# A change to a kernel

A Trainium2 kernel in raw Bass. Each change is traced through the code before it is run; then its result is given, and at the end why.

## The inputs

From the reference program:

~~~python
D_MODEL = 1024
BATCH = 1
SEQ = 512
DEPTH = 2
CTX_LEN = 256
GRID_W = 64
D_MIX = D_MODEL
D_CONV = D_MIX // 2
CONV_WIDTH = 31
H_MLSTM = 4
D_MLSTM = D_MIX - D_CONV
HD_MLSTM = D_MLSTM // H_MLSTM
MLSTM_CHUNK = 64
N_GATES = 4
EVEN_IN = 2 * D_CONV + 4 * D_MLSTM + N_GATES * H_MLSTM
D_POOL = D_MIX // 4
POOL_WINDOWS = (2, 4, 8, 16)
POOL_GROUP = D_POOL // len(POOL_WINDOWS)
HEAD_DIM = 128
N_Q_HEADS = (D_MIX - D_POOL) // HEAD_DIM
N_KV_HEADS = 2
Q_PER_KV = N_Q_HEADS // N_KV_HEADS
D_Q = N_Q_HEADS * HEAD_DIM
D_KV = N_KV_HEADS * HEAD_DIM
ODD_IN = D_POOL + D_Q + 2 * D_KV
Q_BLOCK = 128
ROPE_THETA = 10000.0
D_FF = 256 * ((8 * D_MODEL // 3 + 255) // 256)
FFN_CONV_WIDTH = 3
N_EVEN = (DEPTH + 1) // 2
N_ODD = DEPTH // 2
EPS = 1e-6
ADA_STD = 0.5
kernel_name = 'hybrid_conv_mlstm_pool_gqa_dit_block'
~~~

The reference program's inputs, by name, type and shape:

~~~text
x: float32 [1, 512, 1024]
c: float32 [1, 1024]
ctx: float32 [1, 256, 1024]
c_ctx: float32 [1024]
ada_w: float32 [2, 1024, 6144]
ada_b: float32 [2, 6144]
mix_pre_g: float32 [2, 1024]
mix_post_g: float32 [2, 1024]
ffn_pre_g: float32 [2, 1024]
ffn_post_g: float32 [2, 1024]
ffn_w_in: float32 [2, 1024, 5632]
ffn_conv_w: float32 [2, 3, 2816]
ffn_w_out: float32 [2, 2816, 1024]
even_w_in: float32 [1, 1024, 3088]
even_w_out: float32 [1, 1024, 1024]
conv_dw_w: float32 [1, 31, 512]
conv_ln_g: float32 [1, 512]
conv_ln_b: float32 [1, 512]
mlstm_gate_b: float32 [1, 4, 4]
mlstm_norm_g: float32 [1, 512]
odd_w_in: float32 [1, 1024, 1536]
odd_w_out: float32 [1, 1024, 1024]
pool_w: float32 [1, 4, 64, 64]
pool_scale: float32 [1, 256]
q_norm_g: float32 [1, 128]
k_norm_g: float32 [1, 128]
~~~

## The kernel

This version passes the check below. Parts that the changes do not touch are left out, as marked.

~~~python
from collections import namedtuple
from contextlib import ExitStack
import numpy as np
import concourse.bass as bass
from concourse import mybir
F32 = mybir.dt.float32
F32R = mybir.dt.float32r
ALU = mybir.AluOpType
ACT = mybir.ActivationFunctionType
AX = mybir.AxisListType
P = 128
D = 1024
# ... lines 13 to 15 left out
T = LAT + CTX
NT = T // P
NL = LAT // P
# ... lines 19 to 27 left out
N_Q, N_KV = 6, 2
# ... lines 29 to 41 left out
class Steps:
    def __init__(self, eng, sem):
        self.eng, self.sem, self.count, self.reg, self.per, self.first = eng, sem, 0, None, 0, 0
    def done(self, ins):
        self.count += 1
        ins.then_inc(self.sem, 1)
        return self.value()
    def value(self):
        return self.count if self.reg is None else self.reg * self.per + self.count
    def wait(self, value=None):
        self.eng.wait_ge(self.sem, self.value() if value is None else value)
# ... lines 53 to 120 left out
ITEMS += [("X", h - 1, 0) if q == "X" else ("S", h, q) for h in range(1, HEADS) for q in (0, 1, 2, 3, 4, 5, "X")]
PAIRS = {"out0": (2, 0, 1, 3), "out1": (1, 2, 0, 3)}
def build(nc, a, out):
# ... lines 124 to 126 left out
    with ctx:
        used = {}
        def sem(name):
            if name not in used:
                used[name] = ctx.enter_context(nc.semaphore(name))
            return used[name]
# ... lines 133 to 167 left out
        ADA = at[0]
# ... lines 169 to 238 left out
        ptile = place("ptile", [P, 2, T], offset=A0 + 68480)
        pT = place("pT", [P, 2, T], offset=A0 + 74624)
        q_lo = place("q_lo", [P, 8, LAT], F32R, offset=A0)
        k_lo = place("k_lo", [P, N_KV, T], F32R, offset=A0 + 16384)
        q_hi = [place(f"q_hi{q}", [P, LAT], F32R, offset=W_EDGE + 2048 * q if q < 4 else A0 + 34304 + 2048 * (q - 4))
                for q in range(N_Q)]
        k_hi = place("k_hi", [P, N_KV, T], F32R, offset=ADA + 9216)
        acol = place("acol", [P, 36], offset=ADA)
        arow = place("arow", [P, 24, 4], offset=ADA + 256)
        minus = place("minus", [P, 24], offset=ADA + 640)
        acc = ctx.enter_context(nc.psum_tensor("acc", [P, 2, 2, 2 * 512], F32))
# ... lines 250 to 261 left out
        h_ready, h0_ready = sem("h_ready"), sem("h0_ready")
# ... lines 263 to 367 left out
        def _(sp):
# ... lines 369 to 448 left out
            for l in range(2):
# ... lines 450 to 478 left out
                for g, off, count, chunks in SEGMENTS[l]:
# ... lines 480 to 497 left out
                    elif ahead:
# ... lines 499 to 629 left out
        def token_products(pe, name, lhs, ready, freed=None, amid=None, begun=False):
# ... lines 631 to 634 left out
            for a in range(2):
                if a and t.edge:
                    for j in range(nt):
# ... lines 638 to 640 left out
                        elif j >= 2:
# ... lines 642 to 684 left out
        def _(pe):
# ... lines 686 to 810 left out
            for z, (kind, hd, q) in enumerate(ITEMS):
# ... lines 812 to 820 left out
                elif not z:
# ... lines 822 to 887 left out
            def head_sums(first_tile, end_tile, to):
                for m in range(first_tile, end_tile):
                    pe.wait_ge(sem("asq_ready"), m + 1)
                    tiles, first = (NL, NL * (m % 2)) if m < N_Q else (NT, NT * (m - N_Q))
# ... lines 892 to 907 left out
            def heads_23():
                pe.wait_ge(sem("rot_taken"), 1)
                pe.wait_ge(sem("sums_taken"), 1)
                head_sums(2, 4, bank(own, 0, 1))
                rotated(1, other)
            def heads_45():
                psum_free(pe, U["vin"])
                pe.wait_ge(sem("rot_taken"), 2)
                head_sums(4, 6, bank(other, 0, 0))
                rotated(2, other)
            product(pe, U["in1"] + 2, G["in1"] + 4, h, always, segs=SEGS[LAT], amid=heads_01)
            product(pe, U["in1"] + 3, G["in1"] + 6, h, always, segs=SEGS[LAT], amid=heads_23)
            tile_wait("down02", 2)
            pe.wait_ge(sem("sums_taken"), 2)
            product(pe, U["kin"], G["kin"], h, always, amid=heads_45)
            def scores(n):
                hd, i = divmod(n, NL)
                if n >= 2:
                    pe.wait_ge(sem("score_exp"), n - 1)
                if not i:
                    pe.wait_ge(sem("query_low"), hd + 1)
                    pe.wait_ge(sem("qk_ready"), hd // 3 + 1)
                c = slice(i * P, (i + 1) * P)
                for q, (w, x_) in enumerate(((q_hi[hd][:, c], k_hi), (q_hi[hd][:, c], k_lo), (q_lo[:, 2 + hd, c], k_hi))):
                    for t0, t1 in SEGS[T]:
                        last = nc.tensor.matmul(acc[:, 0, n % 2, t0:t1], w, x_[:, hd // 3, t0:t1], start=(q == 0), stop=(q == 2))
                last.then_inc(sem("score_full"), 1)
            u, n = U["vin"], G["vin"]
            psum_free(pe, u)
            pe.wait_ge(low, n + 6)
            pe.wait_ge(sem("sums_taken"), 3)
            for j in range(NT):
                if j == 2:
                    pe.wait_ge(sem("rot_taken"), 3)
                c = slice((j % 4) * 256, (j % 4) * 256 + 256)
                for k in range(KD):
                    slot = (n + k // 4) % 4
                    for q, (w, x) in enumerate(((w_hi, h_hi), (w_hi, h_lo), (w_lo, h_hi))):
                        last = nc.tensor.matmul(acc[:, u % 2, j // 4, c], x[:, k, j * P:(j + 1) * P], w[:, slot, k % 4, :],
                                                start=(k == 0 and q == 0), stop=(k == KD - 1 and q == 2))
                if j == 3:
                    last.then_inc(sem("v_tiles"), 1)
                if j == NT - 1:
                    last.then_inc(unit_done, 1)
                if j == 0:
                    psum_free(pe, U["att"])
                    pe.wait_ge(sem("pooled"), 1)
                    for m in range(2):
                        last = nc.tensor.matmul(bank(own, m, 0), poolw[:, m, :], pu[:, m, 8:8 + LAT], start=True, stop=True)
                    last.then_inc(sem("pool_full"), 1)
                    pe.wait_ge(sem("rot_taken"), 3)
                    head_sums(N_Q, N_Q + 1, bank(other, 1, 1))
                if j == 1:
                    head_sums(N_Q + 1, N_Q + 2, bank(other, 1, 1))
                    rotated(3, own)
                if j == 3:
                    pe.wait_ge(sem("pool_taken"), 1)
                    pe.wait_ge(sem("rot_taken"), 4)
                    pe.wait_ge(sem("kdiag_ready"), 2)
                    for m in range(2):
                        for t0, t1 in SEGS[T]:
                            last = nc.tensor.matmul(acc[:, own, m, t0:t1], ones[:, :], adiag[:, m, t0:t1], start=True, stop=True)
                    last.then_inc(sem("kb_full"), 1)
                if j == 4:
                    pe.wait_ge(sem("v_taken"), 1)
                    scores(0)
            u = U["att"]
            psum_free(pe, u + 1)
            scores(1)
            def values(n):
                hd, i = divmod(n, NL)
                pe.wait_ge(sem("pT_ready"), n + 1)
                if hd >= 2 and i == 0:
                    pe.wait_ge(h_ready, HEADS + hd - 1)
                c = (hd % 2) * 512 + i * P
                for j in range(NT):
                    last = nc.tensor.matmul(acc[:, 1, 1, c:c + P], v1[:, j, (hd // 3) * HD:(hd // 3 + 1) * HD],
                                            pT[:, n % 2, j * P:(j + 1) * P], start=(j == 0), stop=(j == NT - 1))
                if n < N_Q * NL - 1:
                    last.then_inc(sem("pv_done"), 1)
# ... lines 988 to 993 stand in the diff
                    last = token_step(pe, "out1", h, 0, 0, j)
# ... lines 995 to 1010 stand in the diff
            values(N_Q * NL - 1)
            token_products(pe, "out1", h, lambda k: pe.wait_ge(h_ready, HEADS + k - 1) if k >= 2 else pe.wait_ge(sem("pool_low"), 1),
                           begun=True)
            ffn(1, "out1", LAT)
        @block.scalar
        def _(act):
            sa = Steps(act, sem("act_step"))
            mods_flat = mods[:, :, :, :, :].rearrange("p l c k s -> p l (c k) s")
            def take_high(n, i=0):
                if n >= N_GRANULES:
                    return
                act.wait_ge(raw_full[n % 2], loaded(n, i))
                dst = w_of(n)[0]
                nc.scalar.activation(dst, raw[:, n % 2], ACT.Copy).then_inc(high, 1)
            def unit_high(n, i=0):
                take_high(n, i)
                take_high(n + 1, i)
            def take_ada(l, u, c, i=0):
                bias = (vec0, vec1)[l]
                nv = len(c.vectors)
                for q in range(4):
                    t = 4 * c.cols + q + 4 * c.per_cols * i
                    at_ = 1008 + nv * q
                    dst = mods_flat[:, l, bass.ds(t, 1), :] if nv == 2 else mods_flat[:, l, bass.ds(t, 1), c.vectors[0]]
                    src = acc[:, u % 2, 0, at_:at_ + nv]
                    last = nc.scalar.activation(dst, src.unsqueeze(1) if nv == 2 else src, ACT.Identity, bias=bias[:, bass.ds(t, 1)])
                last.then_inc(ada_out, 1)
            def x_squares(j, q, dst):
                if q:
                    act.wait_ge(sem("x_square"), q)
                nc.scalar.activation(dst, x[:, j, :], ACT.Square, scale=1.0 / 32, accum_out=xsq[:, j:j + 1]
                                     ).then_inc(sem("x_square"), 1)
                act.wait_ge(sem("x_square"), q + 1)
                nc.scalar.activation(xroot[:, 0, j:j + 1], xsq[:, j:j + 1], ACT.Sqrt, bias=eps[:, 0:1]).then_inc(x_root, 1)
            def tile_half(name, j, l, comp):
                q = TOK[name].chain + j
                s_ = stream(j)
                act.wait_ge(turned, q + 1)
                if j >= 2:
                    act.wait_ge(h_tile, q - 1)
                for k in range(4, KD):
                    last = nc.scalar.activation(tb[j % 2][:, k, :], turned_bank(name, j, k), ACT.Identity,
                                                bias=mods[:, l, comp, k, s_:s_ + 1], scale=mods[:, l, comp + 1, k, s_:s_ + 1])
                last.then_inc(t_other, 1)
            def tile_high(name, j):
                act.wait_ge(t_ready, KD + TOK[name].chain + j + 1)
                act.wait_ge(t_other, TOK[name].chain + j + 1)
                nc.scalar.activation(h_hi[:, :, j * P:(j + 1) * P], tb[j % 2][:, :, :], ACT.Copy).then_inc(t_high, 1)
            def y_squares(name, a, j):
                t = TOK[name]
                if name[:3] == "out":
                    tiles_full(act, name, a, j)
                    src = tile_bank(name, a, j)
                else:
                    tile_taken(act, name, a, j)
                    src = y[:, j, 512 * a:512 * a + 512]
                q = t.squares + a * t.nt + j
                if q:
                    act.wait_ge(y_square, q)
                nc.scalar.activation(junk[:, :], src, ACT.Square, scale=1.0 / 32, accum_out=ysq[:, j, a:a + 1]
                                     ).then_inc(y_square, 1)
            def token_part(name, a):
                t, n = TOK[name], G[name]
                for g in range(t.half):
                    granule_used(act, name, a * t.half + g)
                    take_high(n + a * t.half + g + 4)
            def edge(name, l, comp):
                t, n = TOK[name], G[name]
                nt, half, on = t.nt, t.half, name != "down12"
                behind = 1 if name[:3] == "out" else 2
                for g in range(name == "out0", half - 1):
                    granule_used(act, name, g)
                    take_high(n + g + 4)
                for j in range(nt):
                    y_squares(name, 0, j)
                granule_used(act, name, half - 1)
                take_high(n + half + 3)
                if on:
                    take_high(n + half + 4)
                nc.scalar.activation(mark[:, 5:6], eps[:, 0:1], ACT.Sqrt)
# ... lines 1091 to 1216 left out
            sa.wait()
            sa.done(nc.scalar.activation(rows[0:8, 1, :], rows[0:8, 1, :], ACT.Exp, scale=-1.0))
            sa.wait()
# ... lines 1220 to 1284 left out
            def conv_high(t):
                sa.wait()
# ... lines 1287 to 1377 left out
            def square_heads(first_tile, end_tile):
                for m in range(first_tile, end_tile):
                    if m >= 2:
                        act.wait_ge(sem("asq_used"), m - 1)
                    src, tokens = (inb[:, 2 + m, :], LAT) if m < N_Q else (kT[:, m - N_Q, :], T)
# ... lines 1383 to 1415 left out
            square_heads(N_Q, N_Q + N_KV)
# ... lines 1417 to 1431 left out
            def head_high(hd):
                if hd < N_Q - 1:
                    act.wait_ge(sem("pv_done"), NL * (hd + 1))
# ... lines 1435 to 1438 left out
            for n in range(N_Q * NL):
                hd, i_ = divmod(n, NL)
                act.wait_ge(sem("score_max"), n + 1)
                nc.scalar.activation(arow[:, n, 1:2], arow[:, n, 0:1], ACT.Copy, scale=minus[:, n:n + 1]).then_inc(sem("score_bias"), 1)
                act.wait_ge(sem("score_bias"), n + 1)
                if n >= 2:
                    act.wait_ge(sem("pT_full"), n - 1)
                nc.scalar.activation(ptile[:, n % 2, :], acc[:, 0, n % 2, 0:T], ACT.Exp, bias=arow[:, n, 1:2],
                                     scale=acol[:, n:n + 1], accum_out=arow[:, n, 2:3]).then_inc(sem("score_exp"), 1)
# ... lines 1448 to 1452 left out
                elif n == 1:
# ... lines 1454 to 1456 left out
            head_high(N_Q - 1)
# ... lines 1458 to 1460 left out
        def _(dve):
# ... lines 1462 to 1465 left out
            def ada_sums(c, of, i=0, first=0, end=KD):
# ... lines 1467 to 1469 left out
                for k in range(first, end):
                    if k % 2 == 0:
                        dve.wait_ge(ada_full[k // 2], 16 * (seq + 1) + 16 * c.per_seq * i)
                    for e, x_ in enumerate(c.vectors):
# ... lines 1474 to 1476 left out
                        else:
                            if k % 2 == 0:
                                dve.wait_ge(ada_used, used(k - 1))
                            else:
                                sd.wait(sd.value() - (nv - 1))
# ... lines 1482 to 1503 left out
            def x_normed(j, q):
                dve.wait_ge(x_root, q + 1)
                sd.done(nc.vector.reciprocal(xroot[:, 1, j:j + 1], xroot[:, 0, j:j + 1]))
                sd.wait()
# ... lines 1508 to 1522 left out
            def summed(name, g, a, j):
# ... lines 1524 to 1531 left out
                elif g:
# ... lines 1533 to 1569 left out
            def edge(name, l, comp, rows_in):
# ... lines 1571 to 1601 left out
                def added(j):
# ... lines 1603 to 1608 left out
                    sd.done(nc.vector.reciprocal(yroot[:, 1, j:j + 1], yroot[:, 0, j:j + 1]))
                    sd.wait()
# ... lines 1611 to 1618 left out
                def last_added(j):
# ... lines 1620 to 1635 left out
                    sd.done(nc.vector.reciprocal(yroot[:, 1, j:j + 1], yroot[:, 0, j:j + 1]))
                    sd.wait()
# ... lines 1638 to 1701 left out
            def ada_1_sums(e):
                o = 2 + e
                dve.wait_ge(ada0_in[o], 16)
                for k in range(KD):
                    for x_ in range(2):
# ... lines 1707 to 1709 left out
                        else:
                            sd.wait(sd.value() - 1)
# ... lines 1712 to 1716 left out
            def first_mods(p):
# ... lines 1718 to 1721 left out
                elif p == 1:
# ... lines 1723 to 1731 left out
                else:
                    sd.done(ins)
                    sd.wait()
# ... lines 1735 to 1774 left out
            def conv_pair(t, lows):
                dve.wait_ge(sem("sig_used"), t // 2 + 1)
                sd.wait()
                for w in range(TAPS):
# ... lines 1779 to 1782 left out
                    for t_ in (t, t + 1):
# ... lines 1784 to 1787 left out
                        else:
                            sd.wait(sd.value() - 1)
                            sd.done(nc.vector.scalar_tensor_tensor(dst, src, tap, dst, ALU.mult, ALU.add))
                sd.wait()
# ... lines 1792 to 1803 left out
            sd.wait()
            def scan(dst, src, op, other):
                sd.done(nc.vector.tensor_tensor_scan(dst[0][:, con], src[0][:, con], src[0][:, con], 0.0, op, other))
                back = sd.done(nc.vector.tensor_tensor_scan(dst[1][:, ::-1], src[1][:, ::-1], src[1][:, ::-1], 0.0, op, other))
                sd.wait(back)
                sd.done(nc.vector.tensor_tensor_scan(dst[0][:, lat], src[0][:, lat], src[0][:, lat],
                                                     dst[0][:, T - 1:T], op, other))
                sd.wait()
# ... lines 1812 to 1815 left out
            sd.wait()
# ... lines 1817 to 1819 left out
            sd.wait()
# ... lines 1821 to 1833 left out
            for t in range(1, 4):
                sd.wait()
# ... lines 1836 to 1842 left out
            def conv_inverse(c):
                dve.wait_ge(sem("ln_rooted"), 1)
                sd.done(nc.vector.reciprocal(ln_root[:, c:c + 256], ln_root[:, c:c + 256]))
            def conv_normed(t):
                sd.wait()
# ... lines 1848 to 1857 left out
            def head_low(hd):
                dve.wait_ge(sem("mix_high"), hd + 1)
                vt(h_lo[:, 4 + hd, :], merged[hd][:, :], h_hi[:, 4 + hd, :].bitcast(F32), ALU.subtract).then_inc(h_ready, 1)
# ... lines 1861 to 1876 left out
            def forward_sums(hd):
# ... lines 1878 to 1888 left out
                sd.wait()
# ... lines 1890 to 1892 left out
                sd.wait()
                sd.done(nc.vector.reciprocal(den[:, 1], den[:, 1]))
                sd.wait()
# ... lines 1896 to 1907 left out
            def head_inverse(hd):
                dve.wait_ge(sem("hss_ready"), hd + 1)
                sd.done(nc.vector.tensor_scalar(hss[:, 1, :], hss[:, 0, :], 1.0 / HD, EPS, ALU.mult, ALU.add))
                sd.wait()
                nc.vector.reciprocal(hss[:, 1, :], hss[:, 1, :]).then_inc(sem("hss_recip"), 1)
# ... lines 1913 to 1923 left out
            for z, (kind, hd, q) in enumerate(ITEMS):
                dve.wait_ge(sem("slot_full"), z + 1)
                if kind == "X":
# ... lines 1927 to 1937 left out
                if q == 1 and hd >= 2:
                    head_low(hd - 2)
# ... lines 1940 to 1954 left out
            head_low(last - 1)
# ... lines 1956 to 1970 left out
            head_low(last)
# ... lines 1972 to 1977 left out
            def ffn(l, tokens):
# ... lines 1979 to 1982 left out
                for g, off, count, chunks in SEGMENTS[l]:
                    tile, pair = sum(FFN_GROUPS[:g]) + 2 * off, FT // 2 * l + sum(FFN_GROUPS[:g]) // 2 + off
                    with turns(dve, count) as i:
# ... lines 1986 to 1994 left out
                        for w in range(3):
                            for m in range(2):
                                c = ffn_cw[:, l, bass.ds(2 * i + (w * FT + tile + m), 1)]
                                if w:
                                    sd.wait(sd.value() - 1)
# ... lines 2000 to 2040 left out
            sd.wait()
            psum_read(dve, U["in1"])
            sd.done(nc.vector.tensor_copy(pu[:, :, 8:8 + LAT], inb[:, 0:2, :]))
            sd.wait()
            sd.done(vt(ps2[:, :, 1:PW], pu[:, :, 0:PW - 1], pu[:, :, 1:PW], ALU.add))
            sd.wait()
# ... lines 2047 to 2053 left out
            def rotary(v, s_, m):
                dve.wait_ge(sem("rot_full"), v + 1)
                if not m and v:
                    dve.wait_ge(sem("query_turned"), 2 * v)
                x_ = inb[:, 2 + 2 * v + m, :] if v < 3 else kT[:, m, 0:LAT]
                g = vec1[:, 82 + v // 3:83 + v // 3]
                ins = vt(rt1[:, m, :], bank(s_, m, 1), rope[:, 1, :], ALU.mult)
                sd.done(nc.vector.scalar_tensor_tensor(x_, x_, g, rope[:, 0, :], ALU.mult, ALU.mult))
                if m:
                    ins.then_inc(sem("rot_taken"), 1)
                    dve.wait_ge(sem("rot_taken"), v + 1)
                else:
                    ins.then_inc(sem("rot_half"), 1)
                    dve.wait_ge(sem("rot_half"), v + 1)
                sd.wait()
                ins = vt(x_, x_, rt1[:, m, :], ALU.add)
                if v < 3:
                    ins.then_inc(sem("query_turned"), 1)
                else:
                    sd.done(ins)
            def query_low(q):
                dve.wait_ge(sem("query_high"), q + 1)
                vt(q_lo[:, 2 + q, :], inb[:, 2 + q, :], q_hi[q][:, :].bitcast(F32), ALU.subtract).then_inc(sem("query_low"), 1)
            def queries_low(v):
                query_low(2 * v)
                query_low(2 * v + 1)
            def key_low(m):
                dve.wait_ge(sem("keys_high"), m + 1)
                vt(k_lo[:, m, :], kT[:, m, :], k_hi[:, m, :].bitcast(F32), ALU.subtract).then_inc(sem("qk_ready"), 1)
            dve.wait_ge(sem("tab_in"), 16 * 6)
            head_means(1, bank(other, 0, 1), slice(0, 8))
            rotary(0, own, 0)
            rotary(0, own, 1)
            unit_low(n + 8)
            sd.wait()
            sd.done(vt(ps2[0:64, 0, c8], ps2[0:64, 0, c8], icnt[0:64, 0, :], ALU.mult))
            sd.done(vt(ps2[64:128, 0, c8], ps4[64:128, 0, c8], icnt[64:128, 0, :], ALU.mult))
            sd.done(vt(ps2[:, 1, 4:PW - 3], ps4[:, 1, 2:PW - 5], ps4[:, 1, 6:PW - 1], ALU.add))
            head_means(2, bank(own, 0, 1), slice(8, 16))
            rotary(1, other, 0)
            rotary(1, other, 1)
            unit_low(n + 10)
            queries_low(0)
            sd.wait()
            sd.done(vt(ps4[:, 1, c8], ps2[:, 1, 4:4 + LAT], ps2[:, 1, 12:12 + LAT], ALU.add))
            sd.wait()
            sd.done(vt(ps4[64:128, 1, c8], ps4[64:128, 1, c8], icnt[64:128, 1, :], ALU.mult))
            sd.done(vt(ps4[0:64, 1, c8], ps2[0:64, 1, c8], icnt[0:64, 1, :], ALU.mult))
            sd.wait()
            vt(pu[:, 0, c8], ps2[:, 0, c8], pu[:, 0, c8], ALU.subtract)
            vt(pu[:, 1, c8], ps4[:, 1, c8], pu[:, 1, c8], ALU.subtract).then_inc(sem("pooled"), 1)
            head_means(3, bank(other, 0, 0), slice(16, 24))
            rotary(2, other, 0)
            rotary(2, other, 1)
            queries_low(1)
            dve.wait_ge(sem("pool_full"), 1)
            for m in range(2):
                last = nc.vector.tensor_scalar(ps2[:, m, 0:LAT], bank(own, m, 0), vec1[:, 80 + m:81 + m], None, ALU.mult)
            last.then_inc(sem("pool_taken"), 1)
            queries_low(2)
            head_means(4, bank(other, 1, 1), slice(NL * N_Q, 36))
            dve.wait_ge(sem("sums_taken"), 4)
            nc.vector.reciprocal(acol[:, :], acol[:, :]).then_inc(recip, 1)
            rotary(3, own, 0)
            dve.wait_ge(root, 1)
            for m in range(2):
                c = NL * N_Q + NT * m
                vt(adiag[:, m, :].rearrange("p (j t) -> p j t", t=P), ident[:, :].unsqueeze(1).to_broadcast([P, NT, P]),
                   acol[:, c:c + NT].unsqueeze(2).to_broadcast([P, NT, P]), ALU.mult).then_inc(
                       sem("kdiag_ready"), 1)
            rotary(3, own, 1)
            sd.done(nc.vector.tensor_scalar(kT[:, :, LAT:T], kT[:, :, LAT:T], vec1[:, 83:84], None, ALU.mult))
            sd.done(nc.vector.tensor_scalar(minus[:, :], acol[:, 0:NL * N_Q], -scale, None, ALU.mult))
            sd.done(nc.vector.tensor_scalar(acol[:, 0:NL * N_Q], acol[:, 0:NL * N_Q], scale, None, ALU.mult))
            unit_low(n + 12)
            sd.wait()
            dve.wait_ge(sem("kb_full"), 1)
            for m in range(N_KV):
                vt(kT[:, m, :], kT[:, m, :], acc[:, own, m, 0:T], ALU.mult).then_inc(sem("keys_scaled"), 1)
            key_low(0)
            key_low(1)
            def head_low(hd):
                dve.wait_ge(sem("o_high"), hd + 1)
# ... lines 2137 to 2159 stand in the diff
            head_low(N_Q - 1)
            dve.wait_ge(h_ready, HEADS + N_Q)
            nc.vector.tensor_copy(mark[:, 7:8], ident[:, 0:1]).then_inc(set_free[0], 1)
            nc.vector.tensor_copy(mark[:, 8:9], ident[:, 0:1]).then_inc(set_free[1], 1)
            edge("out1", 1, 3, 80)
            ffn(1, LAT)
            edge("down12", 1, 0, 96)
        @block.gpsimd
        def _(pool):
            nc.gpsimd.memset(mark[:, 9:10], 0.0).then_inc(low, 4)
            nc.gpsimd.memset(mark[:, 10:11], 0.0).then_inc(ada_used, 4)
            pool.wait_ge(h0_ready, KD)
            for first, end in ((0, U_LAT), (U_LAT + LAT, U_CTX), (U_CTX + CTX, U_LEN)):
                ins = nc.gpsimd.memset(conv_u[:, :, first:end], 0.0)
            ins.then_inc(sem("conv_zero"), 1)
            pool.wait_ge(unit_done, U["turned"] + 1)
            pool.wait_ge(sem("m_out"), 32)
            nc.gpsimd.memset(v_tok[:, :, :, HD:VW], 1.0).then_inc(sem("v_ones"), 1)
            for kind, hd, q in ITEMS:
                if kind == "S":
                    s_tile = ORDER[q]
                    for e, (d, t0, t1) in STEPS[q]:
                        if t0 <= s_tile * P < t1:
                            pool.wait_ge(sem("e_ready"), 16 * hd + e + 1)
                            block_ = probs[e % 4][:, s_tile * P - t0:s_tile * P - t0 + P]
                            sign = -1 if d else 1
                            nc.gpsimd.affine_select(out=block_, in_=block_, compare_op=ALU.is_ge, fill=0.0, base=0,
                                                    pattern=[[sign, P]], channel_multiplier=-sign).then_inc(sem("e_masked"), 1)
_INS = ("x", "c", "ctx", "c_ctx", "ada_w", "ada_b", "mix_pre_g", "mix_post_g", "ffn_pre_g", "ffn_post_g", "ffn_w_in",
        "ffn_conv_w", "ffn_w_out", "even_w_in", "even_w_out", "conv_dw_w", "conv_ln_g", "conv_ln_b", "mlstm_gate_b",
        "mlstm_norm_g", "odd_w_in", "odd_w_out", "pool_w", "pool_scale", "q_norm_g", "k_norm_g")
def constants():
    freq = HD // 4
    inv = (10000.0 ** (-np.arange(freq, dtype=np.float32) / np.float32(freq))).astype(np.float32)
    t = np.arange(LAT)
    row, col = (t // 64).astype(np.float32), (t % 64).astype(np.float32)
    angle = np.concatenate([row[:, None] * inv, col[:, None] * inv], axis=-1).astype(np.float32)
    of_pair = np.arange(HD) // 2
    rope = np.stack([np.cos(angle)[:, of_pair].T, np.sin(angle)[:, of_pair].T]).astype(np.float32)
    rotate = np.zeros((P, P), np.float32)
    even = np.arange(0, P, 2)
    rotate[even + 1, even] = -1.0
    rotate[even, even + 1] = 1.0
    count = np.zeros((2, P, LAT), np.float32)
    for g, w in enumerate(WINDOWS):
        n = np.clip(t + w // 2, 0, LAT) - np.clip(t - w // 2, 0, LAT)
        count[g // 2, 64 * (g % 2):64 * (g % 2) + 64] = 1.0 / n
    return {"identity": np.eye(P, dtype=np.float32), "rope": rope, "rotate": rotate, "pool_count": count}
def kernel(**inputs):
    import concourse.bacc as bacc
    from concourse.bass_utils import run_bass_kernel_spmd
    nc = bacc.Bacc("TRN2", target_bir_lowering=False, num_devices=1, dynamic_dma_scratch_size=1024)
    arrays, a = {}, {}
    for name, x in [(n, inputs[n]) for n in _INS] + list(constants().items()):
        x = np.ascontiguousarray(x)
        arrays[f"in_{name}"] = x
        a[name] = nc.dram_tensor(f"in_{name}", x.shape, mybir.dt.from_np(x.dtype), kind="ExternalInput").ap()
    out = nc.dram_tensor("out_x", (1, LAT, D), F32, kind="ExternalOutput").ap()
    build(nc, a, out)
    r = run_bass_kernel_spmd(nc, [arrays], core_ids=[0])
    return r.results[0]["out_x"]
~~~

## The check

Each version is built for the chip and then run in the instruction-level simulator with its race detector on. The run must end, and the outputs must be finite and agree with the reference within bounds. A version can fail by a data race, a semaphore race, a deadlock, NaN or inf, wrong values, a read of memory that it has not written, or a refusal by the build. The simulator fills memory that was never written with NaN and refuses most reads of bytes that still belong to an earlier tile.

## Change 1, to the kernel above

~~~diff
--- before.py
+++ after.py
@@ -988,6 +988,7 @@
                 else:
                     last.then_inc(unit_done, 2)
             def first_out(n):
+                pe.wait_ge(sem("score_exp"), n + 1)
                 pe.wait_ge(low, G["out1"] + 5)
                 pe.wait_ge(h_ready, HEADS + 2)
                 for j in (n % 2, n % 2 + 2):
@@ -995,16 +996,16 @@
                 if n == N_Q * NL - 1:
                     last.then_inc(part_used, 1)
             for n in range(N_Q * NL):
+                if n + 2 < N_Q * NL:
+                    scores(n + 2)
+                elif n == N_Q * NL - 2:
+                    first_out(n)
                 pe.wait_ge(sem("pn_ready"), n + 1)
                 if n >= 1:
                     pe.wait_ge(sem("pT_ready"), n)
                 for j in range(NT):
                     last = transpose(acc[:, 1, 0, j * P:(j + 1) * P], ptile[:, n % 2, j * P:(j + 1) * P])
                 last.then_inc(sem("pT_full"), 1)
-                if n + 2 < N_Q * NL:
-                    scores(n + 2)
-                elif n == N_Q * NL - 2:
-                    first_out(n)
                 if n:
                     values(n - 1)
             first_out(N_Q * NL - 1)
@@ -2137,23 +2138,28 @@
                 c = (hd % 2) * 512
                 vt(h_lo[:, 2 + hd, 0:LAT], acc[:, 1, 1, c:c + 512], h_hi[:, 2 + hd, 0:LAT].bitcast(F32), ALU.subtract
                    ).then_inc(h_ready, 1)
-            for n in range(N_Q * NL + 1):
-                if n < N_Q * NL:
-                    dve.wait_ge(sem("score_full"), n + 1)
-                    nc.vector.reduce_max(arow[:, n, 0:1], acc[:, 0, n % 2, 0:T], AX.X).then_inc(sem("score_max"), 1)
-                if n >= 1:
-                    dve.wait_ge(sem("pT_full"), n)
-                    if n >= 3:
-                        dve.wait_ge(sem("pv_done"), n - 2)
-                    nc.vector.tensor_copy(pT[:, (n - 1) % 2, :], acc[:, 1, 0, 0:T]).then_inc(sem("pT_ready"), 1)
-                if n < N_Q * NL:
-                    dve.wait_ge(sem("score_exp"), n + 1)
-                    sd.done(nc.vector.reciprocal(arow[:, n, 3:4], arow[:, n, 2:3]))
-                    sd.wait()
-                    nc.vector.tensor_scalar(ptile[:, n % 2, :], ptile[:, n % 2, :], arow[:, n, 3:4], None, ALU.mult
-                                            ).then_inc(sem("pn_ready"), 1)
-                    if n % NL == 3 and n > NL:
-                        head_low(n // NL - 1)
+            def maximum(n):
+                dve.wait_ge(sem("score_full"), n + 1)
+                nc.vector.reduce_max(arow[:, n, 0:1], acc[:, 0, n % 2, 0:T], AX.X).then_inc(sem("score_max"), 1)
+            def take_turned(n):
+                dve.wait_ge(sem("pT_full"), n + 1)
+                if n >= 2:
+                    dve.wait_ge(sem("pv_done"), n - 1)
+                nc.vector.tensor_copy(pT[:, n % 2, :], acc[:, 1, 0, 0:T]).then_inc(sem("pT_ready"), 1)
+            maximum(0)
+            for n in range(N_Q * NL):
+                dve.wait_ge(sem("score_exp"), n + 1)
+                sd.done(nc.vector.reciprocal(arow[:, n, 3:4], arow[:, n, 2:3]))
+                if n + 1 < N_Q * NL:
+                    maximum(n + 1)
+                if n:
+                    take_turned(n - 1)
+                sd.wait()
+                nc.vector.tensor_scalar(ptile[:, n % 2, :], ptile[:, n % 2, :], arow[:, n, 3:4], None, ALU.mult
+                                        ).then_inc(sem("pn_ready"), 1)
+                if n % NL == 3 and n > NL:
+                    head_low(n // NL - 1)
+            take_turned(N_Q * NL - 1)
             dve.wait_ge(sem("pool_high"), 1)
             vt(h_lo[:, 0:2, 0:LAT], ps2[:, :, 0:LAT], h_hi[:, 0:2, 0:LAT].bitcast(F32), ALU.subtract).then_inc(sem("pool_low"), 1)
             unit_low(G["vin"] + 4)
~~~

### Trace

1. Hunks in order.
- PE `first_out`: adds `pe.wait_ge(sem("score_exp"), n + 1)` ahead of the `low` and `h_ready` waits. It touches the out1 tiles.
- PE loop: `scores(n + 2)` / `first_out(n)` move ahead of the `pn_ready` and `pT_ready` waits and the six transposes into `acc[:, 1, 0]`.
- DVE loop: recut into `maximum(n)` and `take_turned(n)`. The order becomes reciprocal(n), maximum(n+1), take_turned(n-1), `sd.wait()`, scale(n), `pn_ready`, perhaps `head_low`, with `take_turned(23)` after the loop.
- It touches `arow`, `ptile`, `pT`, `acc[:, 0, *]`, `acc[:, 1, 0]`, `score_max`, `pT_ready` and `pn_ready`. N_Q*NL = 24.

2. May scores(n+2) overwrite `acc[:, 0, n % 2]` too early, now that the `pn_ready` wait comes later? Inside, `if n >= 2: pe.wait_ge(sem("score_exp"), n - 1)` is score_exp >= n+1 for argument n+2. For scores(2) it is 1, for scores(13) 12, for scores(23) 22. The (n+1)-th increment is carried by exp(n), the last reader of that half. The DVE maximum of n came earlier, since ACT waits `score_max` n+1 before exp(n). Both readers are ordered by waits inside `scores` itself.

3. first_out(22) writes tiles j = 0, 2. `token_step` and `tile_bank` are left out. The parity of j matches score half 0, whose last content is scores(22). Formerly `pn_ready` 23 implied exp(22). Now the added line waits score_exp >= 23, which is exp(22) itself, with maximum(22) before it. exp(23) may be reading `acc[:, 0, 1]` meanwhile; that is another pair of banks, which the Trainium skill's PSUM page allows, because its collision rule is per bank and quadrant. first_out(23) waits for 24, so half 1 is free as well.

4. Can first_out(22) hang in its new place?
- exp(22) needs score_max 23, given in DVE iteration 21 by maximum(22), and pT_full 21, given by transpose(20).
- `h_ready` HEADS+2 needs head_low(0) and head_low(1), given in DVE iterations 7 and 11.
- `low` G["out1"]+5: Pool seeds 4. With vin two granules and kin before it, out1's first pair is n+12 and n+13. `unit_low(n + 12)` precedes the DVE loop.
None of these needs transpose(22).

5. Start-up. PE issues scores(0) at j == 4 and scores(1) after `psum_free(pe, u + 1)`, then scores(2), waiting score_exp 1. DVE runs maximum(0) on score_full 1, ACT exp(0), DVE reciprocal(0), then maximum(1) on score_full 2.
Does waiting for scores(1) before pn_ready 1 make a cycle? PE issues scores(1) before it ever waits on `pn_ready`. The `psum_free` body is unseen, but in the earlier order maximum(1), and hence exp(1), already depended on it, and at this point DVE has only moved that dependence ahead of scale(0), which no pre-loop PE wait needs. scale(0) follows, pn_ready reaches 1, PE transposes 0, pT_full = 1.

6. Trip 1. DVE: score_exp 2, reciprocal(1), maximum(2) on score_full 3 (PE trip 0), take_turned(0) on pT_full 1, no pv wait, pT_ready 1, scale(1), pn_ready 2. PE: scores(3) on score_exp 2, pn_ready 2, pT_ready 1, transpose(1), values(0) on pT_ready 1. Each wait is met by an earlier trip or an earlier line.

7. Middle trip, n = 9.
- DVE: score_exp 10; maximum(10) needs score_full 11, from PE trip 8's first line, which needs score_exp 9. take_turned(8) needs pT_full 9 (PE trip 8) and pv_done 7 (values(6), PE trip 7). Then scale(9) and pn_ready 10.
- PE trip 8 reaches its first line after values(6), which needs pT_ready 7, given in DVE trip 7. Transpose(8) needs pn_ready 9, from DVE trip 8.
- PE trip 9 runs values(8), with hd = 2 and i = 0: h_ready HEADS+1, from head_low(0) at the end of DVE trip 7. There is no backward edge.

8. head_low(0) in DVE trip 7 waits `o_high` 1, which needs ACT's head_high(0) and pv_done 4 (values(3), PE trip 4). The call site, somewhere in lines 1448 to 1456, is not printed. The old DVE issued maximum(8) only after head_low(0), so the passing version requires the call after exp(7) or earlier. values(3) on PE needs exp(4) through pn_ready 5, so it is no earlier than after exp(4).
If it blocks ACT after exp(4), PE trip 4 needs scores(6) on score_exp 5, then pn_ready 5. DVE trip 4 needs score_full 6 (PE trip 3) and pT_full 4. Neither needs exp(5). The chain holds over the whole window 4 to 7.

9. Slot reuse of `pT`: take_turned(n) waits pv_done n-1, the increment of values(n-2), the reader of the same parity. For n = 2 it is 1, for n = 23 it is 22. The old test `n >= 3`, value n-2, at copy n-1 is the same number. Transposing n into `acc[:, 1, 0]` still waits pT_ready n, the copy of n-1, while DVE reads after pT_full. So PE and DVE are never together in those two banks.

10. Slot reuse of `ptile`: exp(n+2) waits pT_full n+1, hence transpose(n), hence pn_ready n+1, hence scale(n). Scale(n) follows exp(n) by score_exp n+1. This chain is intact.

11. Is the reciprocal seen by the scale? The Trainium skill's VectorE page warns that a same-engine read after write needs a semaphore. `sd.done(...)` precedes maximum and take_turned, neither of which changes `sd.count`, and `sd.wait()` stands directly before `tensor_scalar` with `arow[:, n, 3:4]`. The value waited for is the reciprocal's own count. maximum(n+1) writes `arow[:, n+1, 0:1]`, separate bytes from columns 2 and 3 of row n.

12. Output banks: values of head hd write `acc[:, 1, 1, (hd % 2)*512 ...]`, guarded by `h_ready` HEADS+hd-1, i.e. head_low(hd-2). values(16) needs head_low(2), DVE trip 15; values(20), run in PE trip 21, needs head_low(3), DVE trip 19. head_low reads the opposite bank from the current head.

13. End. DVE trip 23: no maximum(24), by `if n + 1 < N_Q * NL`. take_turned(22) needs pT_full 23 and pv_done 21 (values(20), PE trip 21). Then pn_ready 24, and head_low(4) on o_high 5, needing pv_done 20. PE trip 23: neither branch fires, transpose(23), values(22) on pT_ready 23, first_out(23), then values(23) on pT_ready 24. take_turned(23) needs pT_full 24 and pv_done 22 (values(21), PE trip 22). It closes with counts 24 for score_full, score_max, pn_ready, pT_full and pT_ready, as before.

14. Remaining edges: operands and engines are unchanged, and arithmetic is unchanged. Each of these semaphores keeps its single incrementing engine. The names `maximum` and `take_turned` would matter only if unseen DVE code used the same names later; no printed line does.

15. The forecast is a pass. The riskiest new access is first_out(22) writing score half 0 before transpose(22). It is closed by the added `pe.wait_ge(sem("score_exp"), n + 1)`. The reordered DVE waits form no cycle on any traced trip. The remaining doubt lies in unseen `token_step`, `psum_free` and ACT lines 1448 to 1456.

Verdict before the run: it passes the check (chance of passing: 93 in 100).

### Result

The version passed the check.

## Why change 1 passed

A near version failed with a data race:

~~~text
PsumBankConflict: PSUM bank conflict (core 0): PE WRITE(acc) and the earlier Activation READ(acc) both use PSUM bank 0, partitions 0-31, and nothing orders them: the earlier instruction is Activation instruction #650 and engine PE is only synchronized with Activation instructions through #648.
Prior Instruction I-9625 : ACT Activation wait:S[pT_full]>=21 out=[dt.float32@ptile_139_set:[[1536, 128], [1, 768]], dt.float32@arow_151_set+90:[[96, 128], [1, 1]]] in=[dt.float32@acc_set:[[4096, 128], [1, 768]], dt.float32@arow_151_set+89:[[96, 128], [1, 1]], dt.float32@acol_150_set+22:[[36, 128], [1, 1]], 0] func=ActivationFunctionType.Exp  update:S[score_exp]++1
[cut]
~~~

From that version to this one:

~~~diff
--- before.py
+++ after.py
@@ -989,4 +989,5 @@
                     last.then_inc(unit_done, 2)
             def first_out(n):
+                pe.wait_ge(sem("score_exp"), n + 1)
                 pe.wait_ge(low, G["out1"] + 5)
                 pe.wait_ge(h_ready, HEADS + 2)
~~~

The riskiest move puts `first_out(n)` ahead of `pe.wait_ge(sem("pn_ready"), n + 1)`. In the kernel before the change that wait stood first. `pn_ready` 23 comes after `dve.wait_ge(sem("score_exp"), n + 1)`, so exp(22) had finished before PE wrote out1 tiles over score half 0.

The version that passed keeps this order with `pe.wait_ge(sem("score_exp"), n + 1)` inside `first_out`. For n = 22 it waits for 23, which is exp(22).

The near version differs only by that line. Its message names the reader: `wait:S[pT_full]>=21`, output `arow_151_set+90` (22 * 4 + 2) and scale `acol_150_set+22`, hence exp(22) reading half 0. PE was ordered only through Activation #648. With two Activation instructions per trip that is likely exp(21), matching scores(23), which waits score_exp 22. The PE write to bank 0 is likely the first product of first_out(22), tile j = 0.

The rule is in the message, and the PSUM page agrees: two engines on one bank and quadrant need an order. The scores moved earlier keep their own `score_exp` waits. In the recut DVE loop, `sd.wait()` still stands directly before the scale.

The trace in hindsight. The forecast was right. Step 3 decided it: it named first_out(22) over score half 0, the lost cover of `pn_ready` 23 and the new wait of 23. The near run bears this out. 

Step 3 took the placement of tiles j = 0, 2 from parity, since `token_step` and `tile_bank` are left out; the message confirms bank 0. Step 4 relied on the unprinted value of the DVE's `n`. Step 5 rested on the unseen `psum_free`, and step 8 on the unseen call of `head_high(0)`. The completed run settles that none of these hangs in the simulator. A chip run: not run.

To carry over. When a PSUM write is moved ahead of a semaphore wait in its queue, list the other engines' reads which that wait covered through a chain, and check that a wait still before the write counts the last of them.
